# A change to a kernel

A Trainium2 kernel in raw Bass. Each change is traced through the code before it is run; then its result is given, and at the end why.

## The inputs

From the reference program:

~~~python
D_MODEL = 2048
BATCH = 1
SEQ = 256
DEPTH = 1
CHUNK = 64
EPS = 1e-6
MIX_WIDTH = D_MODEL
SSD_HEAD_DIM = 64
SSD_INNER = MIX_WIDTH // 2
SSD_HEADS = SSD_INNER // SSD_HEAD_DIM
SSD_GROUPS = 2
SSD_STATE = 128
SSD_CONV = 4
SSD_CONV_DIM = SSD_INNER + 2 * SSD_GROUPS * SSD_STATE
FOX_HEAD_DIM = 64
FOX_INNER = MIX_WIDTH - SSD_INNER
FOX_HEADS = FOX_INNER // FOX_HEAD_DIM
Q_BLOCK = 128
PEER_HEADS = 8
PEER_N_KEYS = 128
PEER_N_EXPERTS = PEER_N_KEYS * PEER_N_KEYS
PEER_KEY_DIM = 256
PEER_TOPK = 16
PEER_TOKEN_BLOCK = 128
IN_SPLITS = (SSD_INNER, SSD_CONV_DIM, SSD_HEADS, FOX_INNER, FOX_INNER, FOX_INNER, FOX_HEADS)
IN_PROJ_DIM = sum(IN_SPLITS)
N_MEM = 256
HEAD_DIM = 128
N_ATTN_HEADS = 8
ATTN_WIDTH = N_ATTN_HEADS * HEAD_DIM
CONV_CH = D_MODEL // 2
MIX_WIDTH_2 = ATTN_WIDTH + CONV_CH
IN_WIDTH = 3 * ATTN_WIDTH + 2 * CONV_CH
CONV_K = 31
MOBA_BLOCK = 256
MOBA_TOPK = 3
Q_CHUNK = 64
N_BUCKETS = 32
MAX_DISTANCE = 2048
N_CROSS_HEADS = 4
CROSS_HEAD_DIM = 128
def setup_inputs(seed=0):
    out = dict(first_inputs(seed))
    for name, value in second_inputs(seed + 1).items():
        if name != "x":
            out[name + "_2"] = value
    return out
def setup_inputs(seed=0):
    import zlib
    import numpy as np
    out = dict(_drawn_inputs(seed))
    spreads = {}
    factors = {'g_mix_2': 5.426,
     'conv_b_2': 3.152,
     'conv_ln_g_2': 5.822,
     'conv_ln_b_2': 6.466,
     'g_cross_2': 8.0,
     'g_mem_2': 8.0,
     'g_mlp_2': 9.465,
     'g_final_2': 7.911}
    for name, (base, spread) in spreads.items():
        noise = np.random.default_rng([zlib.crc32(name.encode()), seed]).standard_normal(out[name].shape)
        drawn = base * np.exp(spread * noise) if base else spread * noise
        out[name] = __import__('jax').numpy.asarray(drawn.astype(out[name].dtype))
    for name, factor in factors.items():
        out[name] = (out[name] * factor).astype(out[name].dtype)
    return out
~~~

## The kernel

This version passes the check below. Parts that the changes do not touch are left out, as marked.

~~~python
import numpy as np
import concourse.bass as bass
from concourse import mybir
from concourse.alu_op_type import AluOpType as ALU
from contextlib import ExitStack
F32 = mybir.dt.float32
F32R = mybir.dt.float32r
U32 = mybir.dt.uint32
ACT = mybir.ActivationFunctionType
AX = mybir.AxisListType
P = 128
D = 2048
T = 256
TT = T // P
KT = D // P
# ... lines 16 to 19 left out
NEG = -3.0e38
SSD_INNER, SSD_HEADS, SSD_CONV, XBC_TILES, Z_TILES = 1024, 16, 4, 12, 8
# ... lines 22 to 29 stand in the diff
BUCKETS, REL = 32, 2 * T - 1
FF_ROUNDS = 4
PEER_ROUNDS = 8
STREAM = [("xbc", "F", 12), ("v1", "R", 8), ("z", "F", 8), ("qk1", "F", 16), ("out1", "R", 16), ("wq", "F", 16)]
STREAM += [("u0", "F", 16), ("u1", "F", 16), ("e0", "F", 16), ("e1", "F", 16)]
for _r in range(2, PEER_ROUNDS):
# ... lines 36 to 38 left out
for _r in range(FF_ROUNDS):
# ... lines 40 to 44 left out
for _name, _kind, _n in STREAM:
# ... lines 46 to 64 left out
class Steps:
    def __init__(self, eng, sem):
        self.eng, self.sem, self.n, self.loops = eng, sem, 0, []
# ... lines 68 to 72 left out
    def do(self, inst):
        self.did(inst)
        self.wait()
    def enter(self, var, per):
        self.loops.append((var, per, self.n))
    def leave(self, times):
        _, per, first = self.loops.pop()
# ... lines 80 to 89 left out
def build(nc, x_in, mem_in, stream, cols_in, consts_in, rows_in, wide_in, wdtf_in, keys_in,
          rel_in, onehot_in, u_rows, v_rows, out):
    ctx = ExitStack()
    with ctx:
        base = [-(-nc.sbuf_base // 32) * 32]
        def at(name, shape, dt, offset):
            return nc.alloc_sbuf_tensor_at(name, shape, dt, offset=offset)
        def sb(name, shape, dt=F32):
            size = int(np.prod(shape[1:])) * 4
            t = at(name, shape, dt, base[0])
            base[0] += -(-size // 32) * 32
            return t
        def psum(name):
            return ctx.enter_context(nc.psum_tensor(name, [P, 512], F32))
        def sem(name):
            return ctx.enter_context(nc.semaphore(name))
# ... lines 106 to 113 left out
        a2 = [a2_both[:, :, h, :] for h in range(2)]
        x_at = base[0]
        x = sb("x", [P, TT, D])
        work_at = base[0]
        WORK = 47104
# ... lines 119 to 125 left out
        tmp = sb("tmp", [P, 4, T])
        sp = sb("sp", [P, 6, TT, 32])
        acum = sb("acum", [P, 4, SSD_HEADS])
        stat = sb("stat", [P, 16])
        pick_idx = sb("pick_idx", [G, PICKS], U32)
        pick_f = sb("pick_f", [G, PICKS])
# ... lines 132 to 138 stand in the diff
        root4 = sb("root4", [P, 4])
        eps_ms = sb("eps_ms", [P, TT])
        amax = sb("amax", [P, 4, TT])
        asum = sb("asum", [P, 4, TT])
        assert base[0] <= nc.sbuf_usable_end, (base[0], nc.sbuf_usable_end)
        def C(name, a=0, b=None):
            lo, hi = CONSTS[name]
            return consts[:, lo + a:(hi if b is None else lo + b)]
# ... lines 147 to 172 left out
        pk = work_at + 32768
# ... lines 174 to 180 left out
        picked = at("picked", [P, TT, 3, PICKS], F32, pk + 6656)
# ... lines 182 to 199 left out
        conv = at("conv", [P, CONV_TILES, T], F32, work_at)
        k2 = at("k2", [P, ATTN_HEADS, T], F32, work_at + 8192)
        v2 = at("v2", [P, TT, 1024], F32, work_at + 8192)
# ... lines 203 to 211 stand in the diff
        ckT = at("ckT", [P, 4, T], F32, work_at + 40960)
        cv = at("cv", [P, TT, 512], F32, work_at + 34816)
        junk_part = at("junk_part", [P, 512], F32, work_at + 45056)
        cqT = at("cqT", [P, 4, T], F32, work_at + 24576)
        norm = at("norm", [P, TT, D], F32, work_at)
        bank = [psum(f"bank{i}") for i in range(8)]
# ... lines 218 to 240 left out
        normed = sem("normed")
        tr_done = sem("tr_done")
        tmp_full = sem("tmp_full")
        tmp_split = sem("tmp_split")
# ... lines 245 to 279 left out
        s_wide = sem("s_wide")
# ... lines 281 to 291 left out
        g_write = [sem(f"g_write{i}") for i in range(2)]
        g_early = sem("g_early")
        g_full = [sem(f"g_full{i}") for i in range(4)]
        s_xd = sem("s_xd")
# ... lines 296 to 302 stand in the diff
        s_xm = sem("s_xm")
        sel_done = sem("sel_done")
        sel_added = sem("sel_added")
# ... lines 306 to 313 left out
        g_used = sem("g_used")
# ... lines 315 to 330 left out
        seg_raw = sem("seg_raw")
        s_mem = sem("s_mem")
# ... lines 333 to 338 stand in the diff
        NQ = {n: i for i, n in enumerate(NORMS)}
        SQ = {n: i for i, n in enumerate(n for n in NORMS if n not in ("ln2", "final"))}
        OUT1_FREE, DOWN_FREE = 4 * ROUND0["out1"] + 4, 4 * ROUND0[f"down{FF_ROUNDS - 1}"] + 4
        BUILDS = ["ln1", "ln2"] + [f"u{r}" for r in range(2, PEER_ROUNDS)] + ["gmem", "gmix", "gcross", "gmlp"]
        BUILDS += [f"up{r}" for r in range(FF_ROUNDS)]
        BQ = {n: 16 * i for i, n in enumerate(BUILDS)}
        TRQ = {n: 16 * i for i, n in enumerate(n for n in BUILDS if n[0] != "u")}
# ... lines 346 to 355 left out
        def e0_tile(half, k):
            return e0_both[:, half, k * T:k * T + TD]
        def e1_tile(half, k):
            at0 = k * T if half else E1_HI + k * TD
            return e1_both[:, at0:at0 + TD]
        def e1_pair(k):
            hi = e1_tile(0, k)
# ... lines 363 to 377 stand in the diff
                      pv=[(0, 0, 2 * P, 0), (1, 2 * P, P, P)], width=3 * P)
        FULL = dict(segs=[(0, 2 * P), (2 * P, 2 * P)], turns=[(0, 0), (2 * P, P), (P, 2 * P), (3 * P, 3 * P)],
                    pv=[(0, 0, 2 * P, 0), (1, 2 * P, 2 * P, 0)], width=4 * P)
        FOX = dict(CAUSAL, name="fox", heads=FOX_HEADS, d=64, masked=True, p=fox_p, slots=4, t=fox_t, t_slots=2,
                   s_banks=[4], o_banks=[7, 5], heads_out=2, dst=a2, kt=Z_TILES)
# ... lines 383 to 406 left out
        def _(sp_eng):
# ... lines 408 to 425 left out
        def _(pool):
# ... lines 427 to 445 left out
            for tt in range(TT):
                eng.wait_ge(sq_done, tt + 1)
                own.do(eng.tensor_scalar(stat[:, 4 + tt:5 + tt], stat[:, tt:tt + 1], 1.0 / D, EPS, ALU.mult, ALU.add))
                eng.tensor_tensor(stat[:, 2 + tt:3 + tt], stat[:, 4 + tt:5 + tt], stat[:, 12 + tt:13 + tt], ALU.pow).then_inc(rs_first, 1)
# ... lines 450 to 464 left out
            eng.tensor_tensor(stat[:, 2:4], stat[:, 4:6], stat[:, 12:14], ALU.pow).then_inc(rs_done, 1)
            eng.wait_ge(mm_done, UNIT0["wq"])
            eng.dma_start(keys[:, :, :], keys_in).then_inc(s_keys, 16)
# ... lines 468 to 479 stand in the diff
            def gather(n):
                src = u_rows if n < GJ else v_rows
                eng.indirect_dma_start(got[:, n % 2, :], None, src,
# ... lines 483 to 504 stand in the diff
                        if kind == "u" and k % 4 == 3 and r < PEER_ROUNDS - 1:
                            eng.wait_ge(g_used, 16 * r + k + 1)
                            load_gates(r + 1, k // 4)
                        n = JOB_AT.get((kind, r, k))
                        if n is not None and n + 2 < 2 * GJ:
                            eng.wait_ge(got_used, n + 1)
                            gather(n + 2)
# ... lines 512 to 520 stand in the diff
            eng.wait_ge(mm_done, UNIT0["vg"] + 1)
            eng.dma_start(rel_sb[:, :], rel_in).then_inc(s_rel, 16)
            eng.dma_start(oneh_sb[:, :], onehot_in).then_inc(s_rel, 16)
# ... lines 524 to 531 left out
            eng.dma_start(wide[:, :], wide_in[1:2, :].partition_broadcast(P)).then_inc(s_wide, 16)
            eng.wait_ge(fmean_done, 1)
            eng.tensor_tensor(stat[:, 2:4], stat[:, 4:6], stat[:, 12:14], ALU.pow).then_inc(rs_done, 1)
        @block.scalar
        def _(act):
            eng = nc.scalar
            def hi(landed, k):
                eng.wait_ge(raw_full[k % RAW], landed)
                eng.activation(w_hi[k % SPLIT][:, :], raw[:, k % RAW, :], ACT.Copy).then_inc(hi_done, 1)
# ... lines 541 to 549 left out
            def ahead_rest(u):
                k = u + 2
                eng.wait_ge(mm_done, u + 1)
                eng.activation(w_hi[k % SPLIT][:, PART:UNIT], raw[:, k % RAW, PART:UNIT], ACT.Copy).then_inc(hi_done, 1)
# ... lines 554 to 569 left out
            def row_units(name, pairs, evict=None, last=False, r=None, skip=0):
# ... lines 571 to 577 left out
                if last:
                    for j in range(6):
# ... lines 580 to 586 stand in the diff
                for tt in range(TT):
                    square(name, src, tt)
            def scaled_tile(name, kt):
                eng.wait_ge(tr_done, TRQ[name] + kt + 1)
                eng.activation(BUILT[name][0][:, kt, :], bank[4 + kt % RING[name]][:, 0:T], ACT.Copy, scale=col(name, kt))\
                    .then_inc(tmp_full, 1)
# ... lines 593 to 598 left out
            def head_exp(a, i):
                h = HEAD0[a["name"]] + i
                eng.wait_ge(at_max, h + 1)
                for q, (c, n) in enumerate(a["segs"]):
                    dst = a["p"][:, i % a["slots"], c:c + n]
                    src = dst if a["masked"] else bank[a["s_banks"][i % 2]][:, c:c + n]
                    eng.activation(dst, src, ACT.Exp, bias=amax[:, i % 4, q:q + 1],
                                   scale=1.0 if a["masked"] else stat[:, 2 + q:3 + q],
                                   accum_out=asum[:, i % 4, q:q + 1]).then_inc(at_exp, 1)
            def head_copy(a, i):
# ... lines 609 to 612 left out
                eng.activation(a["t"][:, i % a["t_slots"], 0:a["width"]], bank[6][:, 0:a["width"]], ACT.Copy).then_inc(at_tc, 1)
            junk_early = at("junk_early", [P, D], F32, work_at + 36864)
            junk_late = at("junk_late", [P, D], F32, a2_at)
# ... lines 616 to 639 left out
            def mix_unit(s):
# ... lines 641 to 649 left out
                elif s < 32:
# ... lines 651 to 655 left out
                    for half in range(2):
                        rows64 = slice(64 * half, 64 * half + 64)
                        inst = eng.activation(qk_pad[rows64, t % 4, c + half, :], bank[s % 4][rows64, 0:T], ACT.Copy,
                                              scale=64 ** -0.5 if c == 0 else 1.0)
# ... lines 660 to 701 left out
            def norm_chunk(c):
                cs = slice(c * 512, c * 512 + 512)
                eng.activation(norm[:, 1, cs], x[:, 1, cs], ACT.Copy, scale=stat[:, 3:4]).then_inc(norm_act, 1)
            eng.wait_ge(rs_done, NQ["ln2"] + 1)
# ... lines 706 to 712 left out
            for s in range(WQ_STEPS):
                if s in KEYS_AT:
                    h = KEYS_AT[s]
                    eng.wait_ge(sk_done, h + 1)
                    for tt in range(TT):
                        eng.activation(s_sb[tt][:, 2 * h:2 * h + 2, :], bank[4 + h % 4][:, tt * T:tt * T + T]
                                       .rearrange("p (a n) -> p a n", a=2), ACT.Copy).then_inc(sk_copied, 1)
                if s < 16:
                    eng.wait_ge(mm_done, UNIT0["wq"] + s + 1)
                    eng.activation(qT[:, s, :], bank[s % 4][:, 0:T], ACT.Copy).then_inc(bank_free, 1)
# ... lines 723 to 728 stand in the diff
                eng.activation(sc[:, tt, :, :], sc[:, tt, :, :], ACT.Exp).then_inc(sm_act, 1)
            def evict_group(q):
                block, half = q // 4, (q // 4) % 2
                if q % 4 == 0 and block >= 2:
                    eng.wait_ge(g_write[half], 16 * (block // 2))
                eng.wait_ge(g_mm, 4 * q + 4)
                eng.activation(stage[:, half, :, 4 * (q % 4):4 * (q % 4) + 4].rearrange("p n t -> p t n"),
                               bank[4 + q % 4][:, :].rearrange("p (t n) -> p t n", t=4), ACT.Copy).then_inc(g_evict, 1)
                if q % 4 == 3:
                    eng.wait_ge(g_evict, q + 1)
                    eng.dma_start(gates_d[block, :, :], stage[:, half, :, :].rearrange("p n t -> p (n t)"))\
                        .then_inc(g_write[half], 16)
# ... lines 741 to 743 left out
            for k in range(16):
# ... lines 745 to 748 left out
                eng.activation(act1[:, k, 0:TD], bank[k % 4][:, 0:TD], ACT.Gelu).then_inc(bank_free, 1)
                ahead(u)
                for q in groups[4:]:
                    evict_group(q)
            for name in ("e0", "e1"):
# ... lines 754 to 759 stand in the diff
                    ahead_first(u)
                    eng.wait_ge(mm_done, u + 1)
                    eng.wait_ge(tmp_split, n - 3)
                    eng.activation(tmp[:, j, 0:TD], bank[j][:, TD:2 * TD], ACT.Copy).then_inc(pair_copied, 1)
                    if k < 15:
# ... lines 765 to 779 stand in the diff
                    ahead_first(UNIT0[f"e{r}"] + k)
# ... lines 781 to 787 stand in the diff
                    eng.activation(junk_part[:, :], src[:, tt, c * 512:c * 512 + 512], ACT.Square,
# ... lines 789 to 804 stand in the diff
            for j in range(8):
                if 3 <= j < 7:
                    for kt in range(4 * (j - 3), 4 * (j - 3) + 4):
                        scaled_tile("gmix", kt)
                eng.wait_ge(mm_done, UNIT0["ck"] + j + 1)
                if j < 4:
                    eng.activation(ckT[:, j, :], bank[j][:, 0:T], ACT.Copy).then_inc(bank_free, 1)
                ahead(UNIT0["ck"] + j)
            for tt in range(TT):
                eng.activation(cv[:, tt, :], bank[tt][:, :], ACT.Copy).then_inc(bank_free, 1 + 2 * tt)
            def mix2_unit(s):
# ... lines 816 to 818 left out
                if s < 16 and s % 2 == 0:
                    eng.activation(val[:, i, :], bank[s % 4][:, 0:T], ACT.Copy).then_inc(bank_free, 1)
# ... lines 821 to 824 left out
                elif s < 32 and s % 2 == 0:
                    eng.activation(q2[:, i, :], bank[s % 4][:, 0:T], ACT.Copy, scale=128 ** -0.5).then_inc(bank_free, 1)
                elif s < 32:
                    eng.activation(k2[:, i, :], bank[s % 4][:, 0:T], ACT.Copy).then_inc(bank_free, 1)
# ... lines 829 to 906 left out
        def _(dve):
# ... lines 908 to 920 left out
            def scaled_lo(name, kt):
                dst = BUILT[name]
                eng.wait_ge(tmp_full, BQ[name] + kt + 1)
                eng.scalar_tensor_tensor(dst[1][:, kt, :], bank[4 + kt % RING[name]][:, 0:T], col(name, kt),
                                         dst[0][:, kt, :].bitcast(F32), ALU.mult, ALU.subtract).then_inc(tmp_split, 1)
# ... lines 926 to 972 left out
            def normalise(name, src, dst, wide_n=None):
                eng.wait_ge(rs_done, NQ[name] + 1)
                if wide_n:
                    eng.wait_ge(s_wide, 16 * wide_n)
                for tt in range(TT):
                    if wide_n:
                        i = eng.scalar_tensor_tensor(dst[:, tt, :], src[:, tt, :], stat[:, 2 + tt:3 + tt], wide[:, :],
                                                     ALU.mult, ALU.mult)
                    else:
                        i = eng.tensor_scalar(dst[:, tt, :], src[:, tt, :], stat[:, 2 + tt:3 + tt], None, ALU.mult)
                    i.then_inc(fin if name == "final" else (resid if name == "lnf" else normed), 1)
# ... lines 984 to 1057 left out
            def convolve(n):
# ... lines 1059 to 1065 left out
                for d in (1, 2, 3):
                    inst = eng.scalar_tensor_tensor(t[:, d:T], inT[:, i, 0:T - d], w[3 - d], t[:, d:T], ALU.mult, ALU.add)
# ... lines 1068 to 1200 left out
            for s in range(2 * PEER_HEADS + 6):
# ... lines 1202 to 1209 left out
                    best8(k, (key_rows(one) if one is not None else []) + (pair_rows(two) if two is not None else []))
                if s < 16:
# ... lines 1212 to 1217 stand in the diff
                own.did(eng.tensor_copy(first[:, :], sc[:, tt, :, 0]))
                pf = pos[tt][:, :, :].rearrange("p h k -> p (h k)")
# ... lines 1220 to 1222 left out
                eng.tensor_tensor(sc[:, tt, :, :], sc[:, tt, :, :],
                                  first[:, :].unsqueeze(2).to_broadcast([P, PEER_HEADS, TOPK]),
                                  ALU.subtract).then_inc(sm_dve, 1)
# ... lines 1226 to 1271 left out
            def blocks(ap):
                return ap.rearrange("p (b t) -> p b t", t=TBLOCK)
            def weigh(tile, g, j):
                eng.tensor_tensor(blocks(tile), blocks(tile), gates_of(g, j), ALU.mult).then_inc(g_used, 1)
            def gated0(g):
                if g >= 2:
                    eng.wait_ge(g_full[g], 16)
# ... lines 1279 to 1285 stand in the diff
                own.wait()
                for n in range(4 * g, 4 * g + 4):
                    eng.tensor_tensor(e0_tile(1, n), act0[:, n, 0:TD], e0_tile(0, n).bitcast(F32), ALU.subtract)\
# ... lines 1289 to 1295 stand in the diff
                eng.wait_ge(g_used, 16 + k + 1)
                own.do(eng.tensor_copy(e1_tile(0, k), act1[:, k, 0:TD]))
                eng.tensor_tensor(e1_tile(1, k), act1[:, k, 0:TD], e1_tile(0, k).bitcast(F32), ALU.subtract)\
                    .then_inc(e1_ready, 1)
            def accumulate(r, k):
# ... lines 1301 to 1306 left out
                else:
                    own.do(eng.tensor_tensor(acc, bank[k % 4][:, 0:TD], acc, ALU.add))
                eng.tensor_tensor(acc, bank[k % 4][:, TD:2 * TD], acc, ALU.add).then_inc(bank_free, 1)
            def pair_add(r, k):
                n, j = 16 * (r - 2) + k + 1, k % 4
                eng.wait_ge(pair_copied, n)
# ... lines 1313 to 1346 stand in the diff
                    xs = xm[:, tt, c * 512:c * 512 + 512]
                    eng.tensor_tensor(xs, bank[6 + tt][:, :], xs, ALU.add).then_inc(acc_merged, 1)
            def widen(c):
                if c == 0:
                    eng.wait_ge(s_wide, 16)
                for tt in range(TT):
                    eng.wait_ge(xsq_done, 2 * c + tt + 1)
                    xs = xm[:, tt, c * 512:c * 512 + 512]
                    eng.tensor_tensor(xs, xs, wide_l[:, c * 512:c * 512 + 512], ALU.mult).then_inc(y_ready, 1)
            def means():
# ... lines 1357 to 1360 left out
                eng.scalar_tensor_tensor(mean4[:, 2:4], mean4[:, 0:2], EPS, mean4[:, 2:4], ALU.mult, ALU.add).then_inc(mean_done, 1)
            u1 = UNIT0["u1"]
            eng.wait_ge(g_early, TBLOCKS)
# ... lines 1364 to 1377 left out
            for r in range(2, PEER_ROUNDS):
                for k in range(16):
# ... lines 1380 to 1410 stand in the diff
                    merge((j - 6) // 4)
                if j in (7, 11, 15):
# ... lines 1413 to 1416 left out
            for j in range(8):
# ... lines 1418 to 1421 left out
                if j == 0:
                    eng.wait_ge(root_done, 1)
                    for tt in range(TT):
                        eng.tensor_scalar(norm[:, tt, :], xm[:, tt, :], root4[:, 2 + tt:3 + tt], None, ALU.mult).then_inc(normed, 1)
# ... lines 1426 to 1429 left out
            def tap(i, d):
                w = COLS["cw2"][0] + (CONV_K - 1 - d) * CONV_TILES + i
                w = cols[:, w:w + 1]
                if d == 0:
                    inst = eng.tensor_scalar(conv[:, i, :], val[:, i, :], w, col("cb2", i), ALU.mult, ALU.add)
                else:
                    eng.wait_ge(dve_own, tap_done[i])
                    inst = eng.scalar_tensor_tensor(conv[:, i, d:T], val[:, i, 0:T - d], w, conv[:, i, d:T], ALU.mult, ALU.add)
# ... lines 1438 to 1506 left out
            def square(r, n0):
                def extra(g, j):
                    eng.wait_ge(tmp_full, lin(n0 + j + 1, (r, RT), (g, 4)))
                    own.do(eng.tensor_tensor(tmp[:, j, :], tmp[:, j, :], bank[j][:, 0:T], ALU.add))
                    eng.sem_inc(bank_free, 1)
                    own.do(eng.scalar_tensor_tensor(tmp[:, j, :], tmp[:, j, :], 0.0, tmp[:, j, :], ALU.max, ALU.mult))
                    split(a2, None, tmp[:, j, :], tmp_split, ap=bass.ds(lin(j, (g, 4)), 1))
                return extra
# ... lines 1515 to 1543 left out
        def _(pe):
            eng = nc.tensor
            mm = nc.tensor.matmul
            def feature_unit(j, act_t, built=None, between=None, c0=0, c1=T, tile=None, ready=None):
# ... lines 1548 to 1550 left out
                for kt in range(KT):
# ... lines 1552 to 1558 left out
                    last = mm(o, lo[:, ks], tile(0, kt), start=False, stop=kt == KT - 1)
# ... lines 1560 to 1563 left out
            def paired_unit(j, both, built=None, between=None, c0=0, c1=T, tile=None, ready=None, part=False):
# ... lines 1565 to 1568 left out
                for kt in range(KT):
# ... lines 1570 to 1574 left out
                    pair, last = tile(kt), kt == KT - 1
                    if not last:
                        mm(o, hi[:, ks], pair, start=kt == 0, stop=False)
                    inst = mm(o2, lo[:, ks], pair[:, 0, :], start=False, stop=False, skip_group_check=True)
# ... lines 1579 to 1619 left out
            def turn_tile(name, src, kt):
                ring = RING[name]
                if kt >= ring:
                    eng.wait_ge(tmp_split, BQ[name] + kt - ring + 1)
                for tt in range(TT):
                    last = eng.transpose(bank[4 + kt % ring][:, tt * P:tt * P + P], src[:, tt, kt * P:kt * P + P], C("ident"))
                last.then_inc(tr_done, 1)
# ... lines 1627 to 1662 left out
            for kt in range(KT):
                for n, (w, h) in enumerate([(0, 0), (0, 1), (1, 0)]):
                    last = mm(bank[6][0:32, 0:T], wd[w][:, kt, :], a1[h][:, kt, :], start=kt == 0 and n == 0,
# ... lines 1666 to 1668 left out
            for tt in range(TT):
                last = eng.transpose(bank[7][:, 32 * tt:32 * tt + 32], dtf[:, tt * P:tt * P + P], C("ident")[0:32, 0:32])
# ... lines 1671 to 1685 left out
            def values_turn(n):
# ... lines 1687 to 1692 left out
                for i in range(4):
                    last = eng.transpose(bank[6 + n % 2][:, i * P:i * P + P], inT[:, half * 4 + i, tt * P:tt * P + P], C("ident"))
                last.then_inc(xs_done, 1)
            def arow(n):
# ... lines 1697 to 1700 left out
                for h in range(2):
                    for tt in range(TT):
                        last = mm(bank[4 + n % 2][:, h * T + tt * P:h * T + tt * P + P],
# ... lines 1704 to 1788 left out
                    turn_tile("ln2", norm, kt)
# ... lines 1790 to 1794 left out
            for s in range(WQ_STEPS):
                if s in KEYS_AT:
# ... lines 1797 to 1802 left out
                    for tt in range(TT):
                        for n in (2 * h, 2 * h + 1):
                            c = tt * T + (n % 2) * P
                            last = mm(bank[4 + h % 4][:, c:c + P], qT[:, n, tt * P:tt * P + P], keys[:, n, :],
# ... lines 1807 to 1813 left out
            def picks_turn():
                eng.wait_ge(picks_done, TT)
                for n in range(3):
                    for tt in range(TT):
                        o = bank[6 + n // 2][:, (n % 2) * T + tt * P:(n % 2) * T + tt * P + P]
                        last = eng.transpose(o, picked[:, tt, n, :], C("ident"))
                last.then_inc(pickT_psum, 1)
# ... lines 1821 to 1839 left out
            feature("e0", 16, None, unit=part_unit, tile=e0_pair, c1=TD, ready=lambda kt: eng.wait_ge(a2_ready, Z_TILES + kt + 1))
            feature("e1", 16, None, unit=part_unit, tile=e1_pair, c1=TD, ready=lambda kt: eng.wait_ge(e1_ready, kt + 1))
            def gated_tile(name, r):
                def ready(kt):
                    eng.wait_ge(tmp_split, lin(BQ[name] + kt + 1, (r, RT)))
                return ready
# ... lines 1846 to 1861 stand in the diff
            def acc_turn(c):
                if c > 0:
                    eng.wait_ge(acc_merged, 2 * c)
                eng.wait_ge(bank_free, 4 * ROUND0["e7"] + 4 + 4 * (c + 1))
                for tt in range(TT):
                    for i in range(4):
# ... lines 1868 to 1879 stand in the diff
                eng.wait_ge(bank_free, 4 * ROUND0["e7"] + j + 1)
                part_unit(j, a2_both, c1=TD, ready=gated_tile("u7", None) if j == 0 else None)
# ... lines 1882 to 1884 left out
            for j in range(8):
                if j == 3:
                    eng.wait_ge(normed, 6)
# ... lines 1888 to 2011 left out
    return np.stack([_feature_units(a), _feature_units(b)], axis=1).reshape(-1, P, UNIT)
# ... lines 2013 to 2017 left out
def _bucket(dist):
# ... lines 2019 to 2022 left out
    return np.where(dist < exact, dist, np.minimum(large, BUCKETS - 1))
def _constants():
    p, c = np.arange(P)[:, None], np.arange(P)[None, :]
    tri = (p <= c).astype(np.float32)
    causal = np.where(p >= c, 0.0, NEG).astype(np.float32)
    consts = np.concatenate([
# ... lines 2029 to 2035 stand in the diff
    return np.ascontiguousarray(consts), onehot
def kernel(**inputs):
    import concourse.bacc as bacc
    from concourse.bass_utils import run_bass_kernel_spmd as run
    a = {k: np.asarray(v) for k, v in inputs.items()}
# ... lines 2041 to 2082 left out
~~~

## The check

Each version is built for the chip and then run in the instruction-level simulator with its race detector on. The run must end, and the outputs must be finite and agree with the reference within bounds. A version can fail by a data race, a semaphore race, a deadlock, NaN or inf, wrong values, a read of memory that it has not written, or a refusal by the build. The simulator fills memory that was never written with NaN and refuses most reads of bytes that still belong to an earlier tile.

## Change 1, to the kernel above

~~~diff
--- before.py
+++ after.py
@@ -22,8 +22,9 @@
 FOX_HEADS = 16
 PEER_HEADS, PEER_KEYS, TOPK = 8, 128, 16
 PICKS = PEER_HEADS * TOPK
-G = 32
-GROUPS_G, GJ = P // G, PICKS // (P // G)
+SETS = [(0, 32), (32, 16)]
+G = GJ = sum(n for _, n in SETS)
+SET_DMAS = sum(P // n for _, n in SETS)
 TD = T - G
 TBLOCK, TBLOCKS = 16, TD // 16
 ATTN_HEADS, CONV_TILES, CONV_K, CROSS_HEADS = 8, 8, 31, 4
@@ -132,7 +133,7 @@
         row_idx = sb("row_idx", [P, GJ], U32)
         row_gate = sb("row_gate", [P, GJ])
         row_dot = sb("row_dot", [P, GJ])
-        row_rs = sb("row_rs", [P, 1])
+        row_rs = sb("row_rs", [P, len(SETS)])
         psq = sb("psq", [P, 2, TT, 4])
         half_pow = sb("half_pow", [P, 4])
         mean4 = sb("mean4", [P, 4])
@@ -203,9 +204,11 @@
         ln_buf = at("ln_buf", [P, 2, T], F32, wdtf_at)
         accT = at("accT", [P, KT, T], F32, x_at)
         got = at("got", [P, 2, D], F32, work_at)
+        xw = at("xw", [P, D], F32, work_at)
         wide2 = at("wide2", [P, D], F32, work_at + 8192)
-        h_rows = at("h_rows", [P, D], F32, pk)
-        acc_rows = at("acc_rows", [P, D], F32, pk)
+        rows_at = work_at + 16384 + 4 * TBLOCKS * 4 * TBLOCK * 4
+        set_rows = [at(f"set_rows{i}", [P, D], F32, rows_at + 8192 * i) for i in range(len(SETS))]
+        assert rows_at + 8192 * len(SETS) <= work_at + WORK
         xm = at("xm", [P, TT, D], F32, work_at + 16384)
         mem = at("mem", [P, TT, D], F32, work_at)
         wide_l = at("wide_l", [P, D], F32, pk)
@@ -296,7 +299,10 @@
         idx_done = sem("idx_done")
         s_idx = sem("s_idx")
         s_rows = sem("s_rows")
-        rows_done = sem("rows_done")
+        s_wide2 = sem("s_wide2")
+        xw_done = sem("xw_done")
+        s_xw = sem("s_xw")
+        act_hi = sem("act_hi")
         s_got = [sem(f"s_got{i}") for i in range(2)]
         got_used = sem("got_used")
         row_act = sem("row_act")
@@ -333,6 +339,7 @@
         s_out = sem("s_out")
         fin = sem("fin")
         gates_d = nc.dram_tensor("gates_scratch", (TBLOCKS, P, PEER_KEYS * TBLOCK), F32, kind="Internal").ap()
+        xw_d = nc.dram_tensor("xw_scratch", (G, D), F32, kind="Internal").ap()
         x_d = nc.dram_tensor("x_scratch", (T, D), F32, kind="Internal").ap()
         rel_d = nc.dram_tensor("rel_scratch", (ATTN_HEADS, 512), F32, kind="Internal").ap()
         NORMS = ["ln1", "ln2", "gmem", "gcross", "gmlp", "final"]
@@ -363,15 +370,21 @@
             return bass.AP(tensor=hi.tensor, offset=hi.offset,
                            ap=[[E1_SPAN, P], [k * T - E1_HI - k * TD, 2], [1, TD]])
         PART = 3 * UNIT // 4
-        JOBS_U, JOBS_E = (1, 4, 7, 10, 13), tuple(range(0, 16, 2))
+        JOBS = {"u": (1, 3, 5, 6, 8, 10, 11, 13), "e": (0, 2, 3, 5, 6, 8, 10, 11, 13, 14)}
+        JOBS_FIRST = (3, 5, 6, 8, 9, 11, 12, 13)
+        JOBS_LAST = (1, 3, 5, 7, 9, 11)
         JOB_AT, _n = {}, 0
-        for _r in range(2, PEER_ROUNDS - 1):
-            for _kind, _ks in (("u", JOBS_U), ("e", JOBS_E)):
-                for _k in _ks:
+        for _r in range(2, PEER_ROUNDS):
+            for _kind in "ue":
+                for _k in JOBS_LAST if _r == PEER_ROUNDS - 1 else JOBS_FIRST if (_kind, _r) == ("u", 2) else JOBS[_kind]:
                     if _n < 2 * GJ:
                         JOB_AT[_kind, _r, _k] = _n
                         _n += 1
         assert _n == 2 * GJ
+        def set_of(j):
+            return next(i for i, (t0, n) in enumerate(SETS) if t0 <= j < t0 + n)
+        GMEM_AT = {5 + j: (2 * j, 2 * j + 1) for j in range(5)}
+        GMEM_AT.update({10 + j: (10 + j,) for j in range(6)})
         ROW_ACT_AT = next(at for at, n in JOB_AT.items() if n == GJ)
         HEAD0 = {"fox": 0, "moba": FOX_HEADS, "cross": FOX_HEADS + ATTN_HEADS}
         CAUSAL = dict(segs=[(0, P), (P, 2 * P)], turns=[(0, 0), (P, P), (2 * P, 2 * P)],
@@ -468,12 +481,18 @@
             eng.wait_ge(resid, 2)
             eng.dma_start(x_d.rearrange("(t p) d -> p t d", p=P), x[:, :, :]).then_inc(s_xd, 16)
             eng.wait_ge(s_xd, 16)
+            eng.wait_ge(tr_done, TRQ["ln2"] + 16)
+            eng.dma_start(wide2[0:G, :], wide_in[2:3, :].partition_broadcast(G)).then_inc(s_wide2, 16)
+            eng.wait_ge(xw_done, 1)
+            eng.dma_start(xw_d, xw[0:G, :]).then_inc(s_xw, 16)
             eng.wait_ge(idx_done, 1)
-            for c in range(GROUPS_G):
-                ps, js = slice(c * G, c * G + G), slice(c * GJ, c * GJ + GJ)
-                eng.dma_start(row_idx[ps, :], pick_idx[:, js]).then_inc(s_idx, 16)
-                eng.dma_start(row_gate[ps, :], picked[0:G, 0, 2, js]).then_inc(s_idx, 16)
-                eng.dma_start(row_rs[ps, :], stat[0:G, 2:3]).then_inc(s_idx, 16)
+            for i, (t0, n) in enumerate(SETS):
+                ts = slice(t0, t0 + n)
+                for c in range(P // n):
+                    ps, js = slice(c * n, c * n + n), slice(c * n, c * n + n)
+                    eng.dma_start(row_idx[ps, ts], pick_idx[ts, js]).then_inc(s_idx, 16)
+                    eng.dma_start(row_gate[ps, ts], picked[ts, 0, 2, js]).then_inc(s_idx, 16)
+                    eng.dma_start(row_rs[ps, i:i + 1], stat[ts, 2:3]).then_inc(s_idx, 16)
             def load_gates(r, g):
                 src = gates_d[:, :, (16 * r + 4 * g) * TBLOCK:(16 * r + 4 * g + 4) * TBLOCK]
                 eng.dma_start(gbuf[:, g, :, :], src.rearrange("b p n -> p b n")).then_inc(g_full[g], 16)
@@ -483,22 +502,21 @@
                                        bass.IndirectOffsetOnAxis(ap=row_idx[:, n % GJ:n % GJ + 1], axis=0))\
                     .then_inc(s_got[n % 2], 16)
             for i in range(2):
-                eng.wait_ge(g_write[i], 16 * (TBLOCKS // 2))
+                eng.wait_ge(g_write[i], 16 * ((TBLOCKS + 1 - i) // 2))
             load_gates(0, 2)
             load_gates(0, 3)
             for r in range(1, 3):
                 for g in range(4):
                     eng.wait_ge(g_used, 16 * (r - 1) + 4 * (g + 1))
                     load_gates(r, g)
-            eng.wait_ge(s_idx, 16 * 3 * GROUPS_G)
+            eng.wait_ge(s_idx, 16 * 3 * SET_DMAS)
             eng.wait_ge(mm_done, UNIT0["e1"])
             gather(0)
-            eng.dma_start(wide2[:, :], wide_in[2:3, :].partition_broadcast(P)).then_inc(s_rows, 16)
+            gather(1)
             eng.wait_ge(mm_done, UNIT0["u2"])
-            for c in range(GROUPS_G):
-                eng.dma_start(h_rows[c * G:c * G + G, :], x_d[0:G, :]).then_inc(s_rows, 16)
-            eng.wait_ge(rows_done, 1)
-            gather(1)
+            for i, (t0, n) in enumerate(SETS):
+                src = bass.AP(tensor=xw_d.tensor, offset=t0 * D, ap=[[0, P // n], [D, n], [1, D]])
+                eng.dma_start(set_rows[i][:, :], src).then_inc(s_rows, 16)
             for r in range(2, PEER_ROUNDS):
                 for kind in "ue":
                     for k in range(16):
@@ -512,9 +530,10 @@
             eng.wait_ge(got_used, 2 * GJ)
             eng.dma_start(mem[:, :, :], mem_in.rearrange("(t p) d -> p t d", p=P)).then_inc(s_mem, 16)
             rsqrt("gmem")
-            eng.dma_start(wide_l[:, :], wide_in[0:1, :].partition_broadcast(P)).then_inc(s_wide, 16)
             eng.wait_ge(g_used, 16 * PEER_ROUNDS)
             eng.dma_start(xm[:, :, :], x_d.rearrange("(t p) d -> p t d", p=P)).then_inc(s_xm, 16)
+            eng.wait_ge(sel_done, 2)
+            eng.dma_start(wide_l[:, :], wide_in[0:1, :].partition_broadcast(P)).then_inc(s_wide, 16)
             eng.wait_ge(pow_set, 1)
             eng.wait_ge(mean_done, 1)
             eng.tensor_tensor(root4[:, :], mean4[:, :], half_pow[:, :], ALU.pow).then_inc(root_done, 1)
@@ -580,7 +599,7 @@
                         ahead(u0 + 8 * loops + j)
             def square(name, src, tt):
                 junk = junk_early if name in ("ln1", "ln2") else junk_cross if name == "gcross" else \
-                    acc_rows if name == "gmem" else junk_late
+                    set_rows[0] if name == "gmem" else junk_late
                 eng.activation(junk[:, :], src[:, tt, :], ACT.Square, accum_out=stat[:, tt:tt + 1]).then_inc(sq_done, 1)
                 eng.wait_ge(sq_done, TT * SQ[name] + tt + 1)
             def squares(name, src):
@@ -723,6 +742,7 @@
                     ahead(UNIT0["wq"] + s)
             def gelu0(g, j):
                 eng.activation(act0[:, g * 4 + j, 0:TD], bank[j][:, 0:TD], ACT.Gelu).then_inc(bank_free, 1)
+            eng.wait_ge(s_xw, 16)
             feature("u0", 16, 0, gelu0, unroll=True)
             for tt in range(TT):
                 eng.wait_ge(sm_dve, tt + 1)
@@ -754,6 +774,13 @@
                 for k in range(16):
                     ahead_first(UNIT0[name] + k)
                     ahead_rest(UNIT0[name] + k)
+            def row_gelu():
+                for i, (t0, n) in enumerate(SETS):
+                    ts = slice(t0, t0 + n)
+                    eng.activation(row_dot[:, ts], row_dot[:, ts], ACT.Gelu, scale=row_rs[:, i:i + 1]).then_inc(row_act, 1)
+            def cast(r, k):
+                eng.wait_ge(g_used, 16 * r + k + 1)
+                eng.activation(a2[0][:, k, 0:TD], tmp[:, k % 4, 0:TD], ACT.Copy).then_inc(act_hi, 1)
             for r in range(2, PEER_ROUNDS):
                 for k in range(16):
                     u, n, j = UNIT0[f"u{r}"] + k, BQ[f"u{r}"] + k, k % 4
@@ -765,15 +792,14 @@
                         ahead_rest(u)
                     eng.wait_ge(pair_sum, 16 * (r - 2) + k + 1)
                     eng.activation(tmp[:, j, 0:TD], tmp[:, j, 0:TD], ACT.Gelu).then_inc(tmp_full, 1)
+                    if k >= 1:
+                        cast(r, k - 1)
                     if k == 15:
                         ahead_rest(u)
+                        cast(r, 15)
                     if ("u", r, k) == ROW_ACT_AT:
                         eng.wait_ge(got_used, GJ)
-                        eng.activation(row_dot[:, :], row_dot[:, :], ACT.Gelu, scale=row_rs[:, :]).then_inc(row_act, 1)
-                    if r == PEER_ROUNDS - 1 and k in (6, 8):
-                        eng.wait_ge(sel_done, 1)
-                        eng.wait_ge(s_mem, 16)
-                        square("gmem", mem, (k - 6) // 2)
+                        row_gelu()
                 if r == PEER_ROUNDS - 1:
                     break
                 for k in range(16):
@@ -781,7 +807,7 @@
                     ahead_rest(UNIT0[f"e{r}"] + k)
                     if ("e", r, k) == ROW_ACT_AT:
                         eng.wait_ge(got_used, GJ)
-                        eng.activation(row_dot[:, :], row_dot[:, :], ACT.Gelu, scale=row_rs[:, :]).then_inc(row_act, 1)
+                        row_gelu()
             def part_square(which, src, c):
                 for tt in range(TT):
                     eng.wait_ge(y_ready if which else acc_merged, 2 * c + tt + 1)
@@ -789,16 +815,18 @@
                                    accum_out=psq[:, which, tt, c:c + 1]).then_inc(ysq2_done if which else xsq_done, 1)
                     eng.wait_ge(ysq2_done if which else xsq_done, 2 * c + tt + 1)
             for j in range(16):
-                if j == 0:
-                    scaled_tile("gmem", 0)
-                if j < 15:
-                    scaled_tile("gmem", j + 1)
+                for kt in GMEM_AT.get(j, ()):
+                    scaled_tile("gmem", kt)
                 if j in (7, 11, 15):
                     part_square(0, xm, (j - 7) // 4)
                 if j in (8, 12):
                     part_square(1, xm, (j - 8) // 4)
                 ahead_first(UNIT0["e7"] + j)
                 ahead_rest(UNIT0["e7"] + j)
+                if j < TT:
+                    eng.wait_ge(sel_done, 1)
+                    eng.wait_ge(s_mem, 16)
+                    square("gmem", mem, j)
             part_square(1, xm, 2)
             part_square(0, xm, 3)
             part_square(1, xm, 3)
@@ -1212,6 +1240,9 @@
                     ahead(UNIT0["wq"] + s)
                 else:
                     fill()
+                if s == 2:
+                    eng.wait_ge(s_wide2, 16)
+                    eng.tensor_tensor(xw[0:G, :], x[0:G, 0, :], wide2[0:G, :], ALU.mult).then_inc(xw_done, 1)
             for tt in range(TT):
                 own.did(eng.tensor_copy(top_f[:, :, :], top_i[tt][:, :, :]))
                 tf = top_f[:, :, :].rearrange("p (h two) k -> p h two k", two=2)
@@ -1279,7 +1310,7 @@
                 for j in range(4):
                     weigh(act0[:, 4 * g + j, 0:TD], g, j)
                 if g % 2 == 0:
-                    eng.wait_ge(g_write[g // 2], 16 * (TBLOCKS // 2))
+                    eng.wait_ge(g_write[g // 2], 16 * ((TBLOCKS + 1 - g // 2) // 2))
                 for n in range(4 * g, 4 * g + 4):
                     eng.wait_ge(g_used, n + 1)
                     own.did(eng.tensor_copy(e0_tile(0, n), act0[:, n, 0:TD]))
@@ -1289,7 +1320,7 @@
                         .then_inc(a2_ready, 1)
             def gated1(k):
                 if k == 0:
-                    eng.wait_ge(s_idx, 16 * 3 * GROUPS_G)
+                    eng.wait_ge(s_idx, 16 * 3 * SET_DMAS)
                 if k % 4 == 0:
                     eng.wait_ge(g_full[k // 4], 16 * (1 + (k >= 8)))
                 weigh(act1[:, k, 0:TD], k // 4, k % 4)
@@ -1313,34 +1344,39 @@
                 eng.tensor_tensor(tmp[:, j, 0:TD], tmp[:, j, 0:TD], bank[j][:, 0:TD], ALU.add).then_inc(pair_sum, 1)
                 eng.wait_ge(pair_sum, n)
                 eng.sem_inc(bank_free, 1)
-            def gating(r, k):
+            def gate_hidden(r, k):
                 g, j = k // 4, k % 4
-                t = tmp[:, j, 0:TD]
                 if j == 0:
                     eng.wait_ge(g_full[g], 16 * (r + (g >= 2)))
                 eng.wait_ge(tmp_full, BQ[f"u{r}"] + k + 1)
-                weigh(t, g, j)
-                eng.wait_ge(g_used, 16 * r + k + 1)
-                own.do(eng.tensor_copy(a2[0][:, k, 0:TD], t))
-                eng.tensor_tensor(a2[1][:, k, 0:TD], t, a2[0][:, k, 0:TD].bitcast(F32), ALU.subtract).then_inc(tmp_split, 1)
+                weigh(tmp[:, j, 0:TD], g, j)
+            def act_lo(r, k):
+                eng.wait_ge(act_hi, 16 * (r - 2) + k + 1)
+                eng.tensor_tensor(a2[1][:, k, 0:TD], tmp[:, k % 4, 0:TD], a2[0][:, k, 0:TD].bitcast(F32), ALU.subtract)\
+                    .then_inc(tmp_split, 1)
             def job(n):
                 rows_got = got[:, n % 2, :]
                 if n == GJ:
-                    eng.wait_ge(row_act, 1)
+                    eng.wait_ge(row_act, len(SETS))
                     own.do(eng.tensor_tensor(row_gate[:, :], row_gate[:, :], row_dot[:, :], ALU.mult))
+                if n == 0:
+                    eng.wait_ge(s_rows, 16 * len(SETS))
                 eng.wait_ge(s_got[n % 2], 16 * (n // 2 + 1))
+                m = n % GJ
+                rows_set, g = set_rows[set_of(m)], row_gate[:, m:m + 1]
                 if n < GJ:
-                    inst = eng.tensor_tensor_reduce(rows_got, rows_got, h_rows[:, :], 1.0, 0.0, ALU.mult, ALU.add, row_dot[:, n:n + 1])
-                elif n == GJ:
-                    inst = eng.tensor_scalar(acc_rows[:, :], rows_got, row_gate[:, 0:1], None, ALU.mult)
+                    inst = eng.tensor_tensor_reduce(rows_got, rows_got, rows_set[:, :], 1.0, 0.0, ALU.mult, ALU.add, row_dot[:, n:n + 1])
+                elif m in [t0 for t0, _ in SETS]:
+                    inst = eng.tensor_scalar(rows_set[:, :], rows_got, g, None, ALU.mult)
                 else:
                     eng.wait_ge(got_used, n)
-                    inst = eng.scalar_tensor_tensor(acc_rows[:, :], rows_got, row_gate[:, n - GJ:n - GJ + 1], acc_rows[:, :],
-                                                    ALU.mult, ALU.add)
+                    inst = eng.scalar_tensor_tensor(rows_set[:, :], rows_got, g, rows_set[:, :], ALU.mult, ALU.add)
                 inst.then_inc(got_used, 1)
-            def sel_add():
-                eng.wait_ge(sel_done, 1)
-                eng.tensor_copy(accT[:, :, 0:G], bank[4][:, :].rearrange("p (k g) -> p k g", g=G)).then_inc(sel_added, 1)
+            def sel_add(i):
+                t0, n = SETS[i]
+                b = bank[(4, 6)[i]][:, 0:KT * n]
+                eng.wait_ge(sel_done, i + 1)
+                eng.tensor_copy(accT[:, :, t0:t0 + n], b.rearrange("p (k g) -> p k g", g=n)).then_inc(sel_added, 1)
             def merge(c):
                 for tt in range(TT):
                     eng.wait_ge(acc_turned, 2 * c + tt + 1)
@@ -1380,31 +1416,29 @@
                     pair_add(r, k)
                     if k < 15:
                         ahead(UNIT0[f"u{r}"] + k)
-                    gating(r, k)
+                    gate_hidden(r, k)
+                    if k > 0:
+                        act_lo(r, k - 1)
                     if k == 15:
+                        act_lo(r, 15)
                         ahead(UNIT0[f"u{r}"] + k)
-                    if (r, k) == (2, 1):
-                        eng.wait_ge(s_rows, 16 * (1 + GROUPS_G))
-                        eng.tensor_tensor(h_rows[:, :], h_rows[:, :], wide2[:, :], ALU.mult).then_inc(rows_done, 1)
-                        eng.wait_ge(rows_done, 1)
                     if ("u", r, k) in JOB_AT:
                         job(JOB_AT["u", r, k])
-                    if (r, k) == (PEER_ROUNDS - 1, 5):
-                        sel_add()
-                    if (r, k) == (PEER_ROUNDS - 1, 11):
-                        normalise("gmem", mem, mem)
+                    if (r, k) == (PEER_ROUNDS - 1, 6):
+                        sel_add(0)
                 for k in range(16 if r < PEER_ROUNDS - 1 else 0):
                     accumulate(r, k)
                     ahead(UNIT0[f"e{r}"] + k)
                     if ("e", r, k) in JOB_AT:
                         job(JOB_AT["e", r, k])
             for j in range(16):
-                if j == 0:
-                    scaled_lo("gmem", 0)
-                if j < 15:
-                    scaled_lo("gmem", j + 1)
+                for kt in GMEM_AT.get(j, ()):
+                    scaled_lo("gmem", kt)
                 accumulate(7, j)
                 ahead(UNIT0["e7"] + j)
+                if j == 2:
+                    sel_add(1)
+                    normalise("gmem", mem, mem)
                 if j in (6, 10, 14):
                     if j == 6:
                         eng.wait_ge(s_xm, 16)
@@ -1846,16 +1880,18 @@
             with eng.Fori(0, PEER_ROUNDS - 3) as r:
                 feature("u2", 16, a1_both, r, unit=part_unit, rb=EB, c0=G)
                 feature("e2", 16, a2_both, r, unit=part_unit, rb=EB, c1=TD, ready=gated_tile("u2", r))
-            def sel_rows(h):
+            def sel_rows(i, h):
+                t0, n = SETS[i]
                 if h == 0:
-                    eng.wait_ge(got_used, 2 * GJ)
+                    eng.wait_ge(got_used, GJ + t0 + n)
                 for kt in range(8 * h, 8 * h + 8):
-                    last = mm(bank[4][:, kt * G:kt * G + G], acc_rows[:, kt * P:kt * P + P], C("sel"), start=True, stop=True)
+                    last = mm(bank[(4, 6)[i]][:, kt * n:kt * n + n], set_rows[i][:, kt * P:kt * P + P], C("sel", t0, t0 + n),
+                              start=True, stop=True)
                 if h == 1:
                     last.then_inc(sel_done, 1)
             for k in range(16):
-                if k in (2, 3):
-                    sel_rows(k - 2)
+                if k in (3, 4):
+                    sel_rows(0, k - 3)
                 eng.wait_ge(split_done, UNIT0["u7"] + k + 1)
                 eng.wait_ge(bank_free, 4 * ROUND0["u7"] + k + 1)
                 part_unit(k, a1_both, c0=G)
@@ -1868,12 +1904,13 @@
                         last = eng.transpose(bank[6 + tt][:, i * P:i * P + P], accT[:, 4 * c + i, tt * P:tt * P + P], C("ident"))
                     last.then_inc(acc_turned, 1)
             for j in range(16):
-                if j == 0:
-                    eng.wait_ge(sel_added, 1)
-                    eng.wait_ge(normed, 4)
-                    turn_tile("gmem", mem, 0)
-                if j < 15:
-                    turn_tile("gmem", mem, j + 1)
+                if j in (0, 1):
+                    sel_rows(1, j)
+                if j == 5:
+                    eng.wait_ge(sel_added, 2)
+                    eng.wait_ge(normed, 6)
+                for kt in GMEM_AT.get(j, ()):
+                    turn_tile("gmem", mem, kt)
                 if j in (5, 9, 13):
                     acc_turn((j - 5) // 4)
                 eng.wait_ge(split_done, UNIT0["e7"] + j + 1)
@@ -2029,7 +2066,7 @@
         np.eye(P, dtype=np.float32), tri, np.ones((P, P), np.float32), -tri, 1 - tri,
         (p + c == P - 1).astype(np.float32), np.zeros((P, P), np.float32), causal,
         np.broadcast_to(np.arange(P, dtype=np.float32), (P, P)),
-        (p % G == np.arange(G)[None, :]).astype(np.float32)], axis=1)
+        *[(p % n == np.arange(n)[None, :]).astype(np.float32) for _, n in SETS]], axis=1)
     onehot = np.zeros((BUCKETS, REL), np.float32)
     j = np.arange(REL)
     onehot[_bucket(np.maximum(T - 1 - j, 0)), j] = 1.0
~~~

### Trace

1. The diff in order.
- Constants: SETS [(0,32),(32,16)], G=GJ=48, SET_DMAS=4+8=12, TD=208, TBLOCKS=13.
- `row_rs` gets two columns. `xw`, `set_rows[0..1]`, `xw_d` and the semaphores s_wide2, xw_done, s_xw, act_hi are new; h_rows, acc_rows and rows_done go.
- The job tables change, and GMEM_AT and set_of appear.
- Pool: wide2 and xw DMAs, index DMAs per set, two early gathers, set_rows loads, later wide_l.
- ACT: wait on s_xw, `row_gelu`, `cast`, gmem squares moved into e7 and gmem tiles placed by GMEM_AT.
- DVE: xw product, g_write counts, gate_hidden/act_lo, jobs, sel_add per set, gmem normalise moved to e7 j=2.
- PE: sel_rows per set in banks 4 and 6, gmem turns from j=5 behind new waits.
- Constants: one selector per set.

2. Job count. u2 takes 8 and e2 takes 10 (18). Rounds 3 to 6 take 18 each (90). u7 takes 6 (96 = 2*48), so the assertion holds. Job 47 is at e4 k=5 and job 48 at e4 k=6; `row_gelu` gives row_act 2, the value that job 48 waits for. Job 80 starts set 1, and job 95 is at u7 k=11.

3. Block counts. The even half writes 7 blocks and the odd half 6; `(TBLOCKS + 1 - i) // 2` gives 14//2=7 and 13//2=6. Both g_write waits match.

4. Space. rows_at is work_at + 16384 + 4*13*4*16*4 = work_at + 29696. Two rows buffers end at 46080, below 47104. set_rows[0] is 29696..37888 and set_rows[1] is 37888..46080.

5. Do the new spans collide with xm (16384..32768), wide_l (32768..40960) or junk_part (45056..47104)? Pool loads xm after `rsqrt("gmem")`, which uses the sums from the squares that write junk into set_rows[0]; its wait lines are left out. Those squares follow sel_done 1. wide_l now waits `sel_done, 2`. junk_part is first written at e7 j=7 after acc_merged, which follows PE's sel_rows(1). These are ordered.

6. xw. Pool waits tr_done TRQ["ln2"]+16 before wide2 overwrites norm's second half; DVE writes xw after s_wide2, hence after those transposes too. Pool stores xw_d after xw_done. Is the store complete before set_rows reads it? Pool has no direct wait, but ACT waits `s_xw, 16` before u0, whose bank_free increments let PE reach UNIT0["u2"], and Pool waits on that mm_done. The chain closes. Whether some left-out wq buffer lies at work_at is not shown. The source pattern [[0,4],[D,32],[1,D]] has 128*D elements and keeps its partition blocking on the DRAM side, as the Trainium skill's DMA page advises.

7. Index DMAs. For set 1, c=7 writes partitions 112..127, columns 32..47, from picks 112..127 of tokens 32..47. The selector p%16 sums these rows back. 12 copies of three DMAs give 16*36, the waited value.

8. Gathers. gather(0) and gather(1) use different halves and semaphores. gather(n+2) waits got_used n+1, so job n has released its half. The first job waits s_rows 32.

9. cast and act_lo. At k=5, ACT copies tmp slot 1 after tmp_split n-3, gelus it, then casts k=4 after g_used 16r+5. DVE does pair_add(5), gate_hidden(5), then act_lo(4) on act_hi 16(r-2)+5. At k=4 DVE needed cast(3), which ACT issued at k=4 after gelu(4); no circle. At k=15 ACT casts 14 and 15, and DVE gates 15 before act_lo(14) and act_lo(15). The previous round's PE readers of a2 precede the mm_done that ACT waits on at u(r).

10. Selection. sel_rows(0) at u7 k=3 needs got_used 80, reached in e6. sel_rows(1) at e7 j=0 needs 96, reached at u7 k=11. Bank 4 holds 16*32=512 columns, bank 6 holds 256. DVE sel_add(1) at j=2 empties bank 6, and PE waits sel_added 2 at j=5 before acc_turn(0) writes bank 6. That order holds.

11. The gmem build. ACT squares at e7 j=0 and 1 after sel_done 1 and s_mem. Pool takes the root, and DVE normalises at j=2. None of this needs PE past unit 1. GMEM_AT covers tiles 0..9 in pairs at j=5..9 and 10..15 singly, alike on PE, ACT and DVE.

12. The other wait at PE j=5 is `eng.wait_ge(normed, 6)`. Who supplies six? The old code had `eng.wait_ge(normed, 4)` before the gmem turns. `normalise("gmem", mem, mem)` gives one increment per tt, two in all, and the old wait guarded both, so its target is the total after gmem: 4. The unchanged PE line `if j == 3: eng.wait_ge(normed, 6)` guards gmix, whose two increments come from DVE's `eng.tensor_scalar(norm[:, tt, :], xm...).then_inc(normed, 1)`: 4+2=6. The two old constants agree with each other.

13. Does the diff add an increment of normed? xw uses xw_done and sel_add uses sel_added. The gmem normalise is moved, not doubled. The ln1 producers lie outside every hunk. So normed stands at 4 after DVE e7 j=2.

14. Could the remaining two arrive while PE waits? They sit in DVE's next `for j in range(8)` at j=0, behind root_done. Pool raises root_done after mean_done, which needs the squares of merged xm. The merges wait acc_turned, which PE produces in acc_turn(0), after the wait at j=5. DVE also cannot pass `accumulate(7, 5)` or the gmem scaled_lo, since PE has issued neither unit 5 nor tile 0. ACT waits at scaled_tile("gmem", 0) for tr_done. The circle is PE on DVE's gmix normalise, and DVE on PE's e7 work.

15. Ranking: the rows-buffer overlaps and the two-engine cast close in the printed lines, given the root's use of the squares. The normed threshold is met on every schedule, without dependence on timing. The forecast is a hang in round e7 at PE j=5, with normed at 4 against a wait for 6.

Verdict before the run: it deadlocks (chance of passing: 4 in 100).

### Result

The version deadlocked.

~~~text
DeadlockException: Deadlock detected!
simulate(): machine quiescent with 42 timeline(s) still parked — deadlock:
  core 0 I-16262: parked on SemWait { wait: SyncWait { sync_type: semaphore, id: 127, ant_name: Some("normed"), wait_mode: sem_ge_imm, wait_value: Some(6), wait_reg: None }, receive_overhead_ns: 29 }
  core 0 I-20897: parked on SemWait { wait: SyncWait { sync_type: semaphore, id: 105, ant_name: Some("split_done"), wait_mode: sem_ge_reg, wait_value: None, wait_reg: Some("SP_tmp_164") }, receive_overhead_ns: 0 }
  core 0 I-3567: parked on SemWait { wait: SyncWait { sync_type: semaphore, id: 128, ant_name: Some("tr_done"), wait_mode: sem_ge_imm, wait_value: Some(33), wait_reg: None }, receive_overhead_ns: 8 }
~~~

## Trying a fix

Steps 12 to 15 found this. The first parked wait, `normed` at 6, is PE's at e7 j=5; `tr_done` at 33 is TRQ["gmem"] + 1, the first gmem tile that PE never turned. The gmem normalise brings `normed` to 4, so that wait must ask for 4.

~~~diff
--- before.py
+++ after.py
@@ -1909,5 +1909,5 @@
                 if j == 5:
                     eng.wait_ge(sel_added, 2)
-                    eng.wait_ge(normed, 6)
+                    eng.wait_ge(normed, 4)
                 for kt in GMEM_AT.get(j, ()):
                     turn_tile("gmem", mem, kt)
~~~

DVE normalises gmem at e7 j=2 without needing PE past unit 2, so 4 is reached and both of its increments are still counted before PE reads mem. The later gmix wait for 6 stays right. No space or other count moves. The remaining risk is a second fault in the rest of e7, such as the paired gmem turns against acc_turn, which the hang hid. Chance of passing: 86 in 100.

The patched version passed the check.

The run confirms that a target of 4 at PE's e7 j=5 ends the deadlock and that no second fault shows in this check; the patched version was not run on a chip. The patch cures the fault: the wait still covers both gmem increments, adds no order beyond that and gives up no part of the change. The gmix wait for 6 at j == 3 needs no mending.

## Why change 1 failed

The rule that decides the case is the code's own: a wait on a counting semaphore must not ask for more than can be incremented without passing it. Before the change, the line ahead of the gmem turns asked for 4, which the gmem normalise in u7 supplied, and only the later gmix line asked for 6. A chip would hang too; the Trainium skill's page on debugging hangs lists unsatisfiable semaphore waits as a cause.

The trace in hindsight. Steps 12 to 14 decided it, and they hold.

Step 10 is false in "needs got_used 80, reached in e6": u6 runs jobs 72 to 79 and job 79 is at u6 k=13, so 80 is reached in u6. The order it argued still holds.

Step 11 is false in "None of this needs PE past unit 1": DVE runs `accumulate(7, j)` before `normalise("gmem", mem, mem)` at j = 2, and `accumulate(7, 2)` reads the bank of PE's unit 2. PE issues that unit before its wait at j = 5, so the gmem normalise is still reached.

Step 15 is false in "The normed threshold is met on every schedule": while PE waits at j = 5, `normed` reaches 6 on no schedule. What every schedule meets is the wait itself, so the forecast of a hang stands.

Step 5 rests on the left-out lines of `rsqrt`, and step 6 left open a possible buffer at work_at. The patched version keeps both places as they were, so the check found no fault there; this settles nothing about a chip.

To carry over. When a change moves a producer and its wait on a counting semaphore shared by several stages, recount the total reached at the new wait, and check that no increment it needs comes from a stage that itself depends on work behind that wait.
